# A change to a kernel

A Trainium2 kernel in raw Bass. Each change is traced through the code before it is run; then its result is given, and at the end why.

## The inputs

From the reference program:

~~~python
D_MODEL = 2048
BATCH = 1
SEQ = 256
DEPTH = 1
D_MIX = D_MODEL
D_A = D_MIX // 4
D_B = D_MIX // 4
D_C = D_MIX // 4
D_D = D_MIX // 4
GDN_HEAD_DIM = 128
GDN_HEADS = D_A // GDN_HEAD_DIM
GDN_CONV = 4
GDN_CHUNK = 64
GDN_CHUNK_LOG2 = 6
LRU_BLOCKS = 8
LRU_BLOCK_DIM = D_B // LRU_BLOCKS
LRU_CONV = 4
LRU_C = 8.0
SGU_GROUPS = 4
SGU_GROUP_DIM = D_C // SGU_GROUPS
SGU_CHUNK = 128
SCONV_WIDTH = 3
D_FF = (D_MODEL * 11) // 4
FFN_CONV = 3
IN_SIZES = (D_A, D_A, D_A, D_A, GDN_HEADS, GDN_HEADS, D_B, D_B, 2 * D_C, D_D, D_D, D_D)
N_IN = 4 * D_A + 2 * GDN_HEADS + 2 * D_B + 2 * D_C + 3 * D_D
EPS = 1e-6
HEAD_DIM = 128
ROPE_DIM = HEAD_DIM // 4
ROPE_THETA = 500000.0
BLK = 128
RMS_EPS = 1e-6
DIL_GROUPS = ((128, 1), (512, 4), (2048, 16))
N_DIL_GROUPS = len(DIL_GROUPS)
DIL_HEADS = 4
DIL_WIDTH = N_DIL_GROUPS * DIL_HEADS * HEAD_DIM
DIL_OUT = DIL_HEADS * HEAD_DIM
DIFF_HEADS = 4
DIFF_QK = DIFF_HEADS * 2 * HEAD_DIM
DIFF_OUT = DIFF_HEADS * 2 * HEAD_DIM
D_FF_2 = 5632
def setup_inputs(seed=0):
    out = dict(first_inputs(seed))
    for name, value in second_inputs(seed + 1).items():
        if name != "x":
            out[name + "_2"] = value
    return out
def setup_inputs(seed=0):
    import zlib
    import numpy as np
    out = dict(_drawn_inputs(seed))
    spreads = {}
    factors = {'lru_ba': 8.0,
     'lru_bx': 8.0,
     'sgu_ln_b': 8.0,
     'ffn_conv_b': 6.243,
     'ffn1_norm_2': 8.0,
     'mix_norm_2': 7.817,
     'dil_q_norm_2': 8.0,
     'dil_k_norm_2': 8.0,
     'diff_q_norm_2': 8.0,
     'diff_k_norm_2': 8.0,
     'diff_lk1_2': 8.0,
     'diff_lk2_2': 3.39,
     'diff_subln_2': 8.0,
     'ffn2_norm_2': 8.0}
    for name, (base, spread) in spreads.items():
        noise = np.random.default_rng([zlib.crc32(name.encode()), seed]).standard_normal(out[name].shape)
        drawn = base * np.exp(spread * noise) if base else spread * noise
        out[name] = jnp.asarray(drawn.astype(out[name].dtype))
    for name, factor in factors.items():
        out[name] = (out[name] * factor).astype(out[name].dtype)
    return out
~~~

## The kernel

This version passes the check below. Parts that the changes do not touch are left out, as marked.

~~~python
from contextlib import ExitStack
import numpy as np
import concourse.bass as bass
from concourse import mybir
F32 = mybir.dt.float32
F32R = mybir.dt.float32r
I32 = mybir.dt.int32
ALU = mybir.AluOpType
ACT = mybir.ActivationFunctionType
AX = mybir.AxisListType.X
P = 128
S = 256
DM = 2048
KT = DM // P
# ... lines 15 to 19 left out
FF_TILES = 5632 // P
PAD = 4
# ... lines 22 to 34 left out
CONSTS = {}
# ... lines 36 to 43 left out
        self.eng, self.sem, self.n = eng, sem, 0
# ... lines 45 to 53 left out
    def __init__(self, bodies, tiles, source, first=None, parts=None, woven=False, full=False):
        self.bodies, self.tiles, self.source, self.full = bodies, tiles, source, full
        self.first, self.parts = first or [0] * len(tiles), parts
# ... lines 57 to 63 left out
    def place(self, core, scaled=False, unscaled=0):
        self.chunk0, self.tile0, self.scaled0 = core.chunk, core.tile, core.scaled - unscaled
        self.full0 = core.fulls
# ... lines 67 to 91 left out
        self.flat, self.at = flat, 0
# ... lines 93 to 101 left out
class Core:
    def __init__(self, nc, ctx, d):
# ... lines 104 to 107 left out
        self.h_mem = self.sb("halves_memory", [P, KT, 2, S], F32)
        self.h = self.over(self.h_at, "moving_halves", KT)
        self.arena_at = nc.sbuf_base
        self.arena = self.sb("arena", [P, ARENA_TILES, S], F32)
# ... lines 112 to 118 left out
        self.sq = self.sb("squares", [P, 2, S], F32)
        self.total = self.sb("squares_total", [P, S], F32)
        self.rs = self.sb("token_scale", [P, S], F32)
# ... lines 122 to 125 left out
        self.scratch = self.sb("stage_scratch", [P, SCRATCH], F32)
        self.acc = self.scale_bank = None
# ... lines 128 to 130 left out
        self.x_loaded = [self.sem(f"x_loaded{g}") for g in range(KT // 4)]
# ... lines 132 to 140 stand in the diff
        self.z_free = self.sem("z_free")
        self.y_scaled = self.sem("y_scaled")
        self.x_ready = self.sem("x_ready")
        self.part_high = self.sem("part_high")
        self.part_low = self.sem("part_low")
        self.squared = self.sem("squared")
        self.squares_used = self.sem("squares_used")
# ... lines 148 to 153 left out
        self.hidden_free = self.sem("hidden_free")
# ... lines 155 to 162 left out
        self.squares = 0
        self.totals = 0
        self.norms = 0
        self.xs = 0
        self.ys = 0
# ... lines 168 to 180 left out
        self.acc = self.ps("acc", [P, 2, 2, S], ctx)
# ... lines 182 to 184 left out
        self.full_sums = self.wide[0][:, :, :].rearrange("p (t b) c -> p t (b c)", t=2)
    def sem(self, name):
        return self.ctx.enter_context(self.nc.semaphore(name))
    def v(self, name, j=0, n=1):
        c = VECTORS[name][0] + j
        return self.vec[:, c:c + n] if isinstance(c, int) else self.vec[:, bass.ds(c, n)]
    def c(self, name):
        c, n = CONSTS[name]
        return self.const[:, c:c + n]
# ... lines 194 to 225 left out
def split_high(core, act, n, slot, nk, k0=0):
# ... lines 227 to 230 left out
def split_low(core, dve, n, slot, nk, k0=0):
# ... lines 232 to 236 left out
def steps(core, eng, prod, split, lo=0, hi=None, following=None, hold=False):
# ... lines 238 to 251 left out
    last = hi - 1 if ends else hi
# ... lines 253 to 259 left out
class Held:
# ... lines 261 to 263 left out
        self.core, self.n, self.slot = core, (16 * (c // SLOTS + 1), c), SLOTS - 1
# ... lines 265 to 267 left out
        core = self.core
# ... lines 269 to 273 left out
    def low_first(self, dve):
        core = self.core
        dve.wait_ge(core.half_high, self.count)
        core.nc.vector.tensor_tensor(core.low[:, self.slot, 0:self.HALF, :].rearrange("p a b -> p (a b)"),
                                     core.raw[:, self.slot, 0:self.HALF * P],
                                     core.high[:, self.slot, 0:self.HALF, :].rearrange("p a b -> p (a b)").bitcast(F32),
                                     ALU.subtract).then_inc(core.half_low, 1)
    def low_second(self, dve):
        split_low(self.core, dve, self.n, self.slot, KG, self.HALF)
def multiply_full(core, pe, prod, operand):
    for k in range(KT):
        if k % KG == 0:
            for t in range(2):
                pe.wait_ge(core.full_loaded[2 * (k // KG) + t], 16 * (prod.full0 + 1))
        pe.wait_ge(core.full_ready, KT * prod.full0 + k + 1)
        for t in range(2):
            u = 2 * (k // KG) + t
            last = core.nc.tensor.matmul(core.full_sums[:, t, 0:S], core.raw[:, u, k % KG * P:(k % KG + 1) * P], operand.full[:, k, :],
# ... lines 292 to 306 stand in the diff
            for pair in range(0, nk, 2):
# ... lines 308 to 314 stand in the diff
    if len(own) == 2 and own[1][0] - own[0][0] == 2:
        if t == 0:
            span = 4 if prod.parts is None else KG
            for k in range(0, KG, span):
                for u in range(2):
                    if k == 0:
                        pe.wait_ge(core.acc_free, i * len(prod.tiles) + (prod.tile0 + u + 1))
# ... lines 322 to 337 left out
        for pair in range(0, nk, 2):
# ... lines 339 to 354 left out
        core.last = core.nc.tensor.matmul(acc[:, t % 2, 0, :], core.low[:, u % SLOTS, k, :],
                                          parts[:, prod.first[t] + k0 + k, 0, :],
                                          start=False, stop=(k0 + k == prod.tiles[t] - 1))
# ... lines 358 to 366 left out
        core.last = core.nc.tensor.matmul(acc[:, t % 2, 0, :], core.low[:, u % SLOTS, k, :],
                                          parts[:, prod.first[t] + k0 + k, 0, :],
                                          start=False, stop=(k0 + k == prod.tiles[t] - 1))
def multiply_all_joined(core, pe, prod, acc, before):
    last = prod.bodies - 1
# ... lines 372 to 374 left out
        multiply(core, pe, prod, acc, last, t, joined=t == len(prod.tiles) - 1)
def last_multiplied(core, eng, prod):
    eng.wait_ge(core.slots_free, SLOTS + prod.chunk0 + prod.bodies * prod.per_body)
def pe_steps(core, pe, prod, acc, lo=0, hi=None, before=None):
# ... lines 379 to 400 left out
def multiply_all(core, pe, prod, acc, before=None):
# ... lines 402 to 420 left out
    last = prod.of_tile(t, i)[-1][0]
# ... lines 422 to 436 left out
def with_previous(core, eng, prod, split, following, hold=False):
# ... lines 438 to 445 left out
def add_squares(core, pool, prod, base, all_but_last_body=False):
    n = len(prod.tiles)
    def add(i, t):
        pool.wait_ge(core.squared, i * n + (base + t + 1))
        if isinstance(i, int) and i * n + t == 0:
            core.nc.gpsimd.tensor_copy(core.total[:, :], core.sq[:, 0, :]).then_inc(core.squares_used, 1)
        else:
            pool.wait_ge(core.squares_used, i * n + (base + t + 2))
            core.nc.gpsimd.tensor_tensor(core.total[:, :], core.total[:, :], core.sq[:, t % 2, :],
                                         ALU.add).then_inc(core.squares_used, 1)
    for t in range(n):
        add(0, t)
    with pool.Fori(1, prod.bodies - all_but_last_body) as i:
        for t in range(n):
            add(i, t)
class TokenScale:
    def __init__(self, core, sum_):
        self.core, self.sum, self.norm = core, sum_, core.norms
        self.var, self.tmp = core.sq[:, 0, :], core.sq[:, 1, :]
        core.norms += 1
    def of_total(self):
        self.total_at = self.core.totals
        self.squares = self.core.squares
        self.core.totals += 1
        self.sum_done = (self.core.summed, self.total_at + 1)
        return self
    def of_total_and_last(self):
# ... lines 473 to 482 stand in the diff
        return self
    def sum_total(self, pe):
        core = self.core
        pe.wait_ge(core.squares_used, self.squares + 2)
        core.nc.tensor.matmul(self.sum, core.c("ones"), core.total[:, :], start=True, stop=True).then_inc(core.summed, 1)
    def sum_total_and_last(self, pe):
        core = self.core
        pe.wait_ge(core.squares_used, self.squares)
        core.nc.tensor.matmul(self.sum, core.c("ones"), core.total[:, :], start=True, stop=False)
        for t in range(2):
            pe.wait_ge(core.squared, self.squares + (t - 1))
            core.nc.tensor.matmul(self.sum, core.c("ones"), core.sq[:, t, :], start=False,
                                  stop=(t == 1)).then_inc(core.squares_used, 1)
    def sum_tile(self, pe, k):
        core = self.core
        pe.wait_ge(core.squared, self.base + k + 1)
        core.nc.tensor.matmul(self.sum, core.c("ones"), self.tiles[:, k, :], start=(k == 0),
                              stop=(k == KT - 1)).then_inc(core.squares_used, 1)
# ... lines 501 to 505 left out
        core = self.core
# ... lines 507 to 509 left out
        core = self.core
# ... lines 511 to 517 left out
    def ready(self, eng):
        eng.wait_ge(self.core.rs_ready, self.norm + 1)
def high_part(core, act, k, src, gain):
    core.nc.scalar.activation(core.h[:, k, 0, :], src, ACT.Copy,
                              scale=1.0 if gain is None else gain).then_inc(core.part_high, 1)
def low_part(core, dve, k, src, gain, base):
    dve.wait_ge(core.part_high, k + (base + 1))
    high = core.h[:, k, 0, :].bitcast(F32)
    if gain is None:
        ins = core.nc.vector.tensor_tensor(core.h[:, k, 1, :], src, high, ALU.subtract)
    else:
        ins = core.nc.vector.scalar_tensor_tensor(core.h[:, k, 1, :], src, gain, high, ALU.mult, ALU.subtract)
    ins.then_inc(core.part_low, 1)
class Given:
    def __init__(self, core, sources):
        self.core, self.sources, self.base = core, sources, core.parts
# ... lines 534 to 540 left out
    def on(self, pe):
        return None if not self.sources else lambda t, k: pe.wait_ge(self.core.part_low, self.base + k + 1)
class Normed:
    def __init__(self, core, gain, how, y=None, y_gain=None, squares=None):
        self.core, self.gain, self.how, self.y, self.y_gain, self.x_squares = core, gain, how, y, y_gain, squares
        self.bank = ps = core.scale_bank
        self.y_scale = TokenScale(core, ps[:, 0, :]).of_total_and_last() if how == "residual" else None
        self.scale = TokenScale(core, ps[:, 1, :])
# ... lines 549 to 560 stand in the diff
        if self.how != "prepared":
            core.parts += KT
            core.squares += KT
# ... lines 564 to 570 stand in the diff
        core = self.core
# ... lines 572 to 586 stand in the diff
                    split_high(core, act, (16, 0), 0, KG, HEAD)
# ... lines 588 to 591 left out
                high_part(core, act, k, core.x[:, k, :], self.g(k))
# ... lines 593 to 616 stand in the diff
            eng.wait_ge(core.squared, self.scale.base + k)
            core.carry_wait(eng)
        op(self.x_squares[:, k, :], core.x[:, k, :]).then_inc(core.squared, 1)
    def dve(self, dve):
        core = self.core
        if self.how == "loaded":
# ... lines 623 to 634 left out
        elif self.how == "residual":
            self.held.low_first(dve)
            self.y_scale.variance(dve)
# ... lines 638 to 657 stand in the diff
    def on(self, pe):
        if self.how == "prepared":
            return lambda t, k: pe.wait_ge(self.core.part_low, self.parts + k + 1) if t == 0 else None
        if self.how == "residual":
            return lambda t, k: pe.wait_ge(self.core.part_low, self.base + k + 1) if t == 0 else None
        def before(t, k):
            if t == 0:
                self.scale.sum_tile(pe, k)
                pe.wait_ge(self.core.part_low, self.base + k + 1)
        return before
# ... lines 668 to 674 stand in the diff
    final = (prod.bodies - 1, n - 1)
    acc = core.acc
    def sync(sp):
        stream(core, sp, prod, following)
    def scalar(act):
# ... lines 680 to 685 stand in the diff
            at_end = isinstance(i, int) and (i, t) == final
            if at_end:
                square(*previous)
                last_multiplied(core, act, prod)
                square_tile(core, act, acc[:, t % 2, 0, :], base, i, n, t)
                act.sem_inc(core.cross_ready, 1)
                continue
            take_cross(core, act, prod, acc, i, t)
            if isinstance(i, int) and i == prod.bodies - 1 and t == 0:
# ... lines 695 to 707 stand in the diff
        multiply_all_joined(core, pe, prod, acc, first(pe) if first else operand.on(pe))
    def gpsimd(pool):
        add_squares(core, pool, prod, base, all_but_last_body=True)
    core.squares += prod.bodies * n
    return Programs(sync=sync, scalar=scalar, vector=vector, tensor=tensor, gpsimd=gpsimd)
def w_in_stage(core, prod, mixers, out, following, zeros):
    nc = core.nc
    acc = core.acc
    operand = Normed(core, "pre_mix", "loaded", squares=mixers.conv)
# ... lines 717 to 772 left out
def product_add_stage(core, prod, factor, following, next_gain=None, first=None, x_in=None):
    nc = core.nc
    n = len(prod.tiles)
    squares, xs, parts = core.squares, core.xs, core.parts
    final = (prod.bodies - 1, n - 1)
    acc = core.acc
# ... lines 779 to 787 left out
        for i, t, previous in with_previous(core, act, prod, split_high, following):
# ... lines 789 to 794 left out
    def vector(dve):
# ... lines 796 to 800 left out
        for i, t, previous in with_previous(core, dve, prod, split_low, following):
# ... lines 802 to 808 left out
            nc.vector.scalar_tensor_tensor(x, y[:, t, :], factor, x, ALU.mult, ALU.add).then_inc(core.x_ready, 1)
# ... lines 810 to 815 left out
    def gpsimd(pool):
        if next_gain:
            add_squares(core, pool, prod, squares)
    core.xs += KT
    if next_gain:
        core.parts += KT
        core.squares += KT
    return Programs(sync=sync, scalar=scalar, vector=vector, tensor=tensor, gpsimd=gpsimd)
# ... lines 824 to 829 stand in the diff
    conv, gelu, g = tail[:, 0:2, :], tail[:, 2, :], tail[:, 3, :]
    operand = operand_of()
    if prod.full:
        operand.held, operand.prod = Held(core, prod), prod
    scale = operand.scale
    base = core.pairs
    def tap(i, t, j):
        return core.v("ffn_conv", i * 3 + (t * FF_TILES * 3 + j))
# ... lines 838 to 847 stand in the diff
    def scalar(act):
        def bias_tile(i, t):
            tile_scaled(core, act, prod, i, t)
            nc.scalar.activation(conv[:, t, :], hidden[:, t, PAD:PAD + S], ACT.Identity, scale=tap(i, t, 2),
# ... lines 852 to 855 left out
        def high(i):
            act.wait_ge(core.product_ready, i + (base + 1))
            nc.scalar.activation(g_parts[:, i, 0, :], g, ACT.Copy).then_inc(core.g_high, 1)
        operand.act(act)
        act.sem_inc(core.cross_ready, 2)
# ... lines 861 to 882 left out
    def vector(dve):
# ... lines 884 to 894 left out
        def low(i):
            dve.wait_ge(core.g_high, i + (base + 1))
# ... lines 897 to 907 stand in the diff
            else:
# ... lines 909 to 937 left out
def swiglu_up_stage(core, prod, operand_of, g_parts, following):
    nc = core.nc
    acc = core.acc
    scratch = Region(core.scratch[:, :])
    hidden, silu, g = scratch.take(2, S), scratch.take(S), scratch.take(S)
    operand = operand_of()
    if prod.full:
        operand.held, operand.prod = Held(core, prod), prod
    scale = operand.scale
    base = core.pairs
    used = core.swiglus * prod.bodies
    core.swiglus += 1
# ... lines 950 to 958 stand in the diff
            scale_tile(core, pool, prod, hidden[:, 1, :], i, 1)
    def scalar(act):
        def activate(i):
            tile_scaled(core, act, prod, i, 0)
            act.wait_ge(core.product_ready, i + base)
            nc.scalar.activation(silu, hidden[:, 0, :], ACT.Silu).then_inc(core.hidden_free, 1)
        def high(i):
            act.wait_ge(core.product_ready, i + (base + 1))
            nc.scalar.activation(g_parts[:, i, 0, :], g, ACT.Copy).then_inc(core.g_high, 1)
        operand.act(act)
        if prod.full:
            act.sem_inc(core.cross_ready, 2)
# ... lines 971 to 993 left out
    def vector(dve):
        def gated(i):
            dve.wait_ge(core.hidden_free, i + (used + 2))
            tile_scaled(core, dve, prod, i, 1)
            nc.vector.tensor_tensor(g, silu, hidden[:, 1, :], ALU.mult).then_inc(core.product_ready, 1)
        def low(i):
# ... lines 1000 to 1011 stand in the diff
# ... lines 1012 to 1040 left out
def start_stage(core, first):
    nc = core.nc
    def sync(sp):
        ones, rest = CONSTS["ones"][0], CONSTS["ones"][0] + P
# ... lines 1045 to 1081 left out
Q, K_, V, LRU_X, LRU_G, SGU_V, SGU_U, SC_C, SC_H, SC_B, Z = (4 * j for j in range(11))
# ... lines 1083 to 1085 left out
UNITS = HEADS * HALVES
HD = 128
CHUNK = 64
# ... lines 1089 to 1101 left out
class Mixers:
    def __init__(self, core, prod, proj, parts):
        self.core, self.nc, self.prod, self.proj = core, core.nc, prod, proj
        self.parts, self.base = parts, core.parts + KT
# ... lines 1106 to 1130 left out
        first = Region(flat[:, 0:LRU_X * (PAD + S)])
# ... lines 1132 to 1134 left out
        egrow, decay, attnT, TT, pt0, pw0 = (rest.take(UNITS, P) for _ in range(6))
        self.lru_r = rest.take(4, S)
        parts_at = core.arena_at + 4 * (PROJ_TILES * (PAD + S) + rest.at)
        parts_at += -parts_at % 32
        assert parts_at + 16 * 2 * 2 * HEADS * 4 <= core.arena_at + ARENA_TILES * S * 4
        self.ba_parts = core.nc.alloc_sbuf_tensor_at("ba_halves", [P, KT, 2, 2 * HEADS], F32R, offset=parts_at)
# ... lines 1141 to 1146 stand in the diff
        self.q_sq, self.k_sq, self.q_var, self.k_var, self.l2_tmp = egrow, decay, attnT, TT, pt0
# ... lines 1148 to 1163 left out
        self.g, self.beta = (core.sb(f"small_{n}", [P, HEADS, HALVES], F32) for n in ("g", "beta"))
# ... lines 1165 to 1170 stand in the diff
        self.p_rs, self.p_cols = small[:, 64:64 + HALVES], small[:, 96:96 + 2 * UNITS]
# ... lines 1172 to 1177 stand in the diff
        return ap.rearrange("p h (a c) -> p (h a) c", a=HALVES)
# ... lines 1179 to 1188 left out
        core = self.core
# ... lines 1190 to 1200 left out
    def tensor(self, pe, h_scale, dots_taken):
        nc, core, s = self.nc, self.core, Slots()
        pa, pb, pm, pn = self.pa, self.pb, self.pm, self.pn
        pw, pt, TT = self.pw, self.pt, self.TT
        qT, kT, vT = self.qT, self.kT, self.vT
        def delta(n):
            half, r = n // 2, n % 2
            return half, slice(CHUNK * r, CHUNK * r + CHUNK)
        def powers(it):
            pe.wait_ge(self.p_ready, it + 1)
# ... lines 1211 to 1228 stand in the diff
            pe.wait_ge(self.state_ready, n + 1)
            for h in range(HEADS):
                last = nc.tensor.matmul(pa[:, h, :], self.wT[:, 2 * h + half, :], self.state[:, h, :],
# ... lines 1232 to 1256 left out
                last = nc.tensor.matmul(out, core.c("ones"), src[:, j, :], start=(j == 0), stop=(j == 3))
# ... lines 1258 to 1261 left out
            nc.tensor.matmul((pa, pb)[i // 2][:, at, :], core.c("ones"), (self.q_sq, self.k_sq)[i // 2][:, at, :],
                             start=True, stop=True).then_inc(self.summed, 1)
# ... lines 1264 to 1296 left out
                last = nc.tensor.matmul(out[:, at, :], core.c("ones"), rhs[:, at, :], start=True, stop=True)
# ... lines 1298 to 1319 left out
        for it in range(ITER):
# ... lines 1321 to 1374 left out
            last = nc.tensor.matmul(pa[:, at, :], core.c("ones"), self.o_squares[:, at, :], start=True, stop=True)
# ... lines 1376 to 1403 left out
    def scalar(self, act):
        nc, core, s = self.nc, self.core, Slots()
        pa, pb, pm, pn = self.pa, self.pb, self.pm, self.pn
        conv, cols = self.conv, self.cols
        gcol, tot, ecol, kgs, bec, left = (cols[:, j, :] for j in range(6))
# ... lines 1409 to 1415 stand in the diff
                                 pb[:, 0:HEADS, 0:CHUNK], ACT.Copy).then_inc(self.o_out, 1)
# ... lines 1417 to 1426 left out
        nc.scalar.activation(self.ba_parts[:, :, 0, :], self.w_ba[:, :, :], ACT.Copy).then_inc(self.ba_high, 1)
        for i in range(4):
            at, sq = slice(2 * i, 2 * i + 2), (self.q_sq, self.k_sq)[i // 2][:, 4 * (i % 2):4 * (i % 2) + 4, :]
# ... lines 1430 to 1548 left out
    def part_high(self, act, k):
# ... lines 1550 to 1554 left out
    def part_low(self, dve, k):
# ... lines 1556 to 1564 left out
    def vector(self, dve):
        nc, core, s = self.nc, self.core, Slots()
        pa, pb, pm, pn = self.pa, self.pb, self.pm, self.pn
        conv, cols, proj = self.conv, self.cols, self.proj
        pt, TT, lru_i, lru_r = self.pt, self.TT, self.lru_i, self.lru_r
# ... lines 1570 to 1588 left out
        def newton(step, y, v, t):
# ... lines 1590 to 1594 left out
            else:
# ... lines 1596 to 1606 stand in the diff
            u_by = self.u_sb.rearrange("p (h a) d -> p h a d", a=HALVES)
# ... lines 1608 to 1610 left out
            nc.vector.tensor_tensor(self.v_new[r][rows, :, :], u_by[rows, :, half, :], pa[rows, 0:HEADS, :],
                                    ALU.subtract).then_inc(self.vn_ready, 1)
# ... lines 1613 to 1748 left out
        for it in range(ITER):
# ... lines 1750 to 1869 left out
        nc, core, s = self.nc, self.core, Slots()
# ... lines 1871 to 1913 left out
class Mixed:
    def __init__(self, core, mixers):
        self.core, self.mixers = core, mixers
        assert core.parts == mixers.base
        core.parts += KT
    def act(self, act):
        for k in range(8, KT):
            if k == 12:
                self.mixers.gate_z(act, 1)
            self.mixers.part_high(act, k)
    def dve(self, dve):
        for k in range(8, KT):
            if k == 12:
                self.mixers.mix_z(dve, 1)
            self.mixers.part_low(dve, k)
    def on(self, pe):
        return lambda t, k: pe.wait_ge(self.core.part_low, self.mixers.base + k + 1)
# ... lines 1931 to 1943 left out
        self.core, self.nc = core, core.nc
# ... lines 1945 to 1954 left out
        nc, core, ang, turns, trig = self.nc, self.core, self.ang, self.turns, self.core.trig
# ... lines 1956 to 1975 left out
        self.nc.tensor.matmul(self.p_dot, self.core.c("ones"), self.dots, start=True, stop=True).then_inc(self.dot_done, 1)
# ... lines 1977 to 1982 left out
        nc, core, trig, lam, exps = self.nc, self.core, self.core.trig, self.core.lam, self.exps
# ... lines 1984 to 1989 left out
class Attention:
    SCALE = HD ** -0.5
    UNITS = [(False, h, a) for h in range(HEADS) for a in range(HALVES)] + \
            [(True, h, a) for h in range(HEADS) for a in range(HALVES)]
    def __init__(self, core, proj, lam, memory):
        self.core, self.nc, self.proj, self.lam = core, core.nc, proj, lam
# ... lines 1996 to 2005 left out
        self.pT, self.stats = scratch.take(2 * GROUPS, P), scratch.take(2, 8)
# ... lines 2007 to 2022 left out
        return sum(2 if self.UNITS[m][0] else 1 for m in range(n + 1))
# ... lines 2024 to 2053 left out
    def sum_squares(self, pe):
        pe.wait_ge(self.sq_ready, 3)
        for h in range(HEADS):
            last = self.nc.tensor.matmul(self.p_s[:, h, :], self.core.c("ones"), self.proj[:, DV + h, :],
                                         start=True, stop=True)
        last.then_inc(self.sum_done, 1)
# ... lines 2060 to 2077 left out
        at = (slice(None), slice(0, self.mats(diff)), slice(0, a + 1), slice(None))
# ... lines 2079 to 2146 left out
        self.core, self.attention, self.parts, self.base = core, attention, parts, core.parts
# ... lines 2148 to 2166 left out
def mix_in_stage(core, prod, operand_of, proj, trig, lam, branch_parts, following):
    nc = core.nc
    kept, squared, summed, var_ready, rooted, own, normed, pool_own, vt_done, vt_out, rotated, swapped = (
# ... lines 2170 to 2173 left out
    xs = core.xs
    acc = core.acc
    var, tmp, swap, root, sq = (core.x[:, 2 * j:2 * j + 2, :] for j in (1, 2, 3, 5, 6))
    sq_high, sq_low, ones = (core.over(core.x_at + 4 * S * j, name, 1)[:, 0, :, :] for j, name in (
        (0, "head_squares_high"), (12, "head_squares_low"), (14, "ones_high")))
    ones = ones[:, 0, 0:P]
# ... lines 2180 to 2182 left out
    operand = operand_of()
    scale = operand.scale
# ... lines 2185 to 2187 left out
    UNITS, LAST_V, DIL_UNITS = len(attention.UNITS), QK_BODIES + V_BODIES, HEADS * HALVES
# ... lines 2189 to 2191 left out
    def pair(m):
# ... lines 2193 to 2415 left out
    acc = core.acc
# ... lines 2417 to 2428 left out
        for i, t, previous in with_previous(core, act, prod, split_high, following):
# ... lines 2430 to 2478 left out
def whole(nc, d, out):
# ... lines 2480 to 2483 left out
    def pair(i, t):
        return 2 * i + t
    with ExitStack() as ctx:
# ... lines 2487 to 2500 left out
        p_out = proj_product("w_out", KT, parts=mixed_parts, woven=True).place(core)
        p_up = Product(FF_TILES, [KT, KT], tiles_of("ffn_up", lambda i, t: i + FF_TILES * t), full=True).place(core, scaled=True)
        p_down = proj_product("ffn_down", KT, FF_TILES, g_parts).place(core)
        p_up1 = gate_up_product(1, full=True).place(core, scaled=True)
# ... lines 2505 to 2511 left out
        def after_gated():
            base = core.pairs - FF_TILES
            return lambda pe: gated_ready(core, pe, base)
        proj = Region(core.arena[:, :, :].rearrange("p k s -> p (k s)")).take(PROJ_TILES, PAD + S)
        core.accumulators(ctx)
# ... lines 2517 to 2528 stand in the diff
                                        core.lam, branch_parts, p_branch)
        branch = branch_stage(core, p_branch, core.arena, y_parts, p_out2, branches, x_back, y_low)
        w_out2 = product_add_stage(core, p_out2, 1.0, p_up2, "ffn2_norm",
                                   lambda pe: lambda t, k: pe.wait_ge(y_low, k + 1) if t == 0 else None, x_back)
        up2 = swiglu_up_stage(core, p_up2, lambda: Normed(core, "ffn2_norm", "prepared"), g_parts, p_down2)
# ... lines 2534 to 2652 left out
~~~

## The check

Each version is built for the chip and then run in the instruction-level simulator with its race detector on. The run must end, and the outputs must be finite and agree with the reference within bounds. A version can fail by a data race, a semaphore race, a deadlock, NaN or inf, wrong values, a read of memory that it has not written, or a refusal by the build. The simulator fills memory that was never written with NaN and refuses most reads of bytes that still belong to an earlier tile.

## Change 1, to the kernel above

~~~diff
--- before.py
+++ after.py
@@ -132,9 +132,9 @@
         self.high_ready = self.sem("high_ready")
         self.low_ready = self.sem("low_ready")
         self.full_loaded = [self.sem(f"full_loaded{s}") for s in range(SLOTS)]
-        self.full_used, self.full_ready, self.pool_squared = (self.sem(n) for n in ("full_used", "full_ready", "pool_squared"))
+        self.full_used, self.full_ready = (self.sem(n) for n in ("full_used", "full_ready"))
+        self.y_gained, self.squares_added = self.sem("y_gained"), self.sem("squares_added")
         self.fulls = 0
-        self.pool_squares = 0
         self.slots_free = self.sem("slots_free")
         self.acc_free = self.sem("acc_free")
         self.cross_ready = self.sem("cross_ready")
@@ -292,15 +292,16 @@
                                          start=(k == 0), stop=(k == KT - 1))
             if k % KG == KG - 1:
                 last.then_inc(core.full_used, 1)
-def take_full(core, dve, prod):
-    dve.wait_ge(core.z_free, prod.scaled0 + 2)
+def scale_full(core, dve, prod, scale, out):
+    scale.ready(dve)
     dve.wait_ge(core.full_used, prod.per_body * (prod.full0 + 1))
-    core.nc.vector.tensor_copy(core.z[:, :, :], core.full_sums[:, :, 0:S]).then_inc(core.acc_free, 2)
+    core.nc.vector.tensor_tensor(out, core.full_sums[:, :, 0:S], core.rs[:, :].unsqueeze(1).to_broadcast([P, 2, S]),
+                                 ALU.mult).then_inc(core.z_free, 2)
 def multiply_after_full(core, pe, prod, acc, operand):
     for t in range(2):
         for u, (_, k0, nk) in prod.of_tile(t, 1):
             if k0 == 0:
-                pe.wait_ge(core.acc_free, prod.tile0 + t + 1)
+                pe.wait_ge(core.acc_free, 2 + prod.tile0 + t + 1)
             if u == 3:
                 pe.wait_ge(core.half_low, prod.halves)
             pe.wait_ge(core.low_ready, prod.per_body + prod.chunk0 + u + 1)
@@ -308,7 +309,7 @@
                 multiply_pair(core, prod, acc, t, u, pair, k0, operand.on(pe))
             core.last.then_inc(core.slots_free, 1)
             if u == 1:
-                operand.scale.sum_total(pe)
+                operand.sum_squares(pe)
 def multiply(core, pe, prod, acc, i, t, before=None, beside=None, joined=False):
     pe.wait_ge(core.acc_free, i * len(prod.tiles) + (prod.tile0 + t + 1))
     own = prod.of_tile(t, i)
@@ -473,10 +474,6 @@
         self.squares = self.core.squares
         self.sum_done = (self.core.squares_used, self.squares + 2)
         return self
-    def of_pool_total(self):
-        self.of_total()
-        self.squares += KT
-        return self
     def of_tiles(self, base, tiles):
         self.base, self.tiles = base, tiles
         self.sum_done = (self.core.squares_used, base + KT + 2)
@@ -549,12 +546,12 @@
         if how == "prepared":
             self.scale.of_total()
         elif how == "residual":
-            self.scale.of_pool_total()
-            self.full, self.fulls = core.arena[:, 2 * KT:3 * KT, :], core.fulls
+            self.scale.of_tiles(core.squares, squares)
+            self.full = core.arena[:, 2 * KT:3 * KT, :]
         else:
             self.scale.of_tiles(core.squares, squares)
         self.base, self.xs, self.ys = core.parts, core.xs, core.ys
-        self.squares0, self.pool_squares0 = core.squares, core.pool_squares
+        self.squares0 = core.squares
         self.parts = core.parts - KT
     def passed(self):
         core = self.core
@@ -564,7 +561,6 @@
         if self.how == "residual":
             core.xs += KT
             core.ys += KT
-            core.pool_squares += KT // 2
     def g(self, k):
         return self.core.v(self.gain, k)
     def act(self, act):
@@ -572,15 +568,22 @@
         if self.how == "residual":
             self.held.high(act)
             self.y_scale.root(act)
+            core.nc.scalar.activation(self.y(KT - 2), self.y(KT - 2), ACT.Copy,
+                                      scale=core.v(self.y_gain, KT - 2)).then_inc(core.y_gained, 1)
             for k in range(KT):
                 act.wait_ge(core.x_ready, self.xs + k + 1)
                 core.nc.scalar.activation(self.full[:, k, :], core.x[:, k, :], ACT.Copy, scale=self.g(k)).then_inc(core.full_ready, 1)
-                if k % 2 == 0:
-                    core.nc.scalar.activation(self.x_squares[:, k, :], core.x[:, k, :], ACT.Square).then_inc(core.squared, 2)
-                else:
-                    high_part(core, act, k // 2, core.x[:, k // 2, :], self.g(k // 2))
-            for k in range(KT // 2, KT):
-                high_part(core, act, k, core.x[:, k, :], self.g(k))
+                if k in (5, 7, 9, 11):
+                    self.square_pair(k - 5)
+                if k == 13:
+                    self.high_parts(act, 0)
+            self.high_parts(act, 4)
+            self.high_parts(act, 8)
+            self.square_pair(8)
+            self.square_pair(10)
+            self.high_parts(act, 12)
+            self.square_pair(12)
+            self.square_pair(14)
         if self.how == "loaded":
             for k in range(KT):
                 if k == HEAD:
@@ -593,24 +596,30 @@
                 if k // 4 % 2:
                     self.square(act, k, lambda sq, x: core.nc.scalar.activation(sq, x, ACT.Square))
             split_high(core, act, (16, 3), 3, KG)
-    def pool(self, pool):
-        if self.how != "residual":
-            return
+    def square_pair(self, k):
         core = self.core
-        sq, total = self.x_squares, core.total[:, :]
-        for k in range(1, KT, 2):
-            pool.wait_ge(core.x_ready, self.xs + k + 1)
-            core.nc.gpsimd.tensor_tensor(sq[:, k, :], core.x[:, k, :], core.x[:, k, :], ALU.mult).then_inc(core.pool_squared, 1)
-            pool.wait_ge(core.squared, self.squares0 + k + 1)
-            if k == 1:
-                pool.wait_ge(core.pool_squared, self.pool_squares0 + 1)
-                core.nc.gpsimd.tensor_tensor(total, sq[:, 0, :], sq[:, 1, :], ALU.add).then_inc(core.squares_used, 2)
-                continue
-            pool.wait_ge(core.squares_used, self.squares0 + k + 1)
-            core.nc.gpsimd.tensor_tensor(total, total, sq[:, k - 1, :], ALU.add).then_inc(core.squares_used, 1)
-            pool.wait_ge(core.pool_squared, self.pool_squares0 + k // 2 + 1)
-            pool.wait_ge(core.squares_used, self.squares0 + k + 2)
-            core.nc.gpsimd.tensor_tensor(total, total, sq[:, k, :], ALU.add).then_inc(core.squares_used, 1)
+        core.nc.scalar.activation(self.x_squares[:, k:k + 2, :], core.x[:, k:k + 2, :], ACT.Square).then_inc(core.squared, 2)
+    def high_parts(self, act, k):
+        core = self.core
+        act.wait_ge(core.full_ready, KT * self.prod.full0 + k + 4)
+        core.nc.scalar.activation(core.h[:, k:k + 4, 0, :], self.full[:, k:k + 4, :], ACT.Copy).then_inc(core.part_high, 4)
+    def low_parts(self, dve, k):
+        core = self.core
+        dve.wait_ge(core.part_high, self.base + k + 4)
+        core.nc.vector.tensor_tensor(core.h[:, k:k + 4, 1, :], self.full[:, k:k + 4, :], core.h[:, k:k + 4, 0, :].bitcast(F32),
+                                     ALU.subtract).then_inc(core.part_low, 4)
+    def add_squares(self, dve, to, more, n, after=None):
+        core = self.core
+        if after is not None:
+            dve.wait_ge(core.squares_added, 4 * self.prod.full0 + after)
+        core.nc.vector.tensor_tensor(self.x_squares[:, to:to + n, :], self.x_squares[:, to:to + n, :],
+                                     self.x_squares[:, more:more + n, :], ALU.add).then_inc(core.squares_added, 1)
+    def sum_squares(self, pe):
+        core = self.core
+        pe.wait_ge(core.squares_added, 4 * self.prod.full0 + 4)
+        for k in range(2):
+            last = core.nc.tensor.matmul(self.scale.sum, core.c("ones"), self.x_squares[:, k, :], start=(k == 0), stop=(k == 1))
+        last.then_inc(core.squares_used, KT)
     def square(self, eng, k, op):
         core = self.core
         if k and k % 4 == 0:
@@ -638,20 +647,26 @@
             self.held.low_second(dve)
             self.y_scale.refine(dve)
             self.y_scale.ready(dve)
-            for k in range(KT + 1):
-                if k < KT:
-                    core.nc.vector.scalar_tensor_tensor(self.y(k), self.y(k), core.v(self.y_gain, k), core.rs[:, :],
-                                                        ALU.mult, ALU.mult).then_inc(core.y_scaled, 1)
-                if k:
-                    dve.wait_ge(core.y_scaled, self.ys + k)
-                    core.nc.vector.tensor_tensor(core.x[:, k - 1, :], core.x[:, k - 1, :], self.y(k - 1),
-                                                 ALU.add).then_inc(core.x_ready, 1)
-            for k in range(KT):
-                if k == KT // 2:
-                    take_full(core, dve, self.prod)
-                if k == 0:
-                    dve.wait_ge(core.x_ready, self.xs + KT)
-                low_part(core, dve, k, core.x[:, k, :], self.g(k), self.base)
+            dve.wait_ge(core.y_gained, (KT - 1) * (self.prod.full0 + 1))
+            groups = [(0, 1), (1, 1)] + [(k, 2) for k in range(2, KT, 2)]
+            for j in range(len(groups) + 1):
+                if j < len(groups):
+                    k, n = groups[j]
+                    core.nc.vector.tensor_tensor(self.y(k, n), self.y(k, n), core.rs[:, :].unsqueeze(1).to_broadcast([P, n, S]),
+                                                 ALU.mult).then_inc(core.y_scaled, n)
+                if j:
+                    k, n = groups[j - 1]
+                    dve.wait_ge(core.y_scaled, self.ys + k + n)
+                    core.nc.vector.tensor_tensor(core.x[:, k:k + n, :], core.x[:, k:k + n, :], self.y(k, n),
+                                                 ALU.add).then_inc(core.x_ready, n)
+            dve.wait_ge(core.squared, self.squares0 + 8)
+            self.add_squares(dve, 0, 4, 4)
+            for k in range(0, KT, 4):
+                self.low_parts(dve, k)
+            dve.wait_ge(core.squared, self.squares0 + KT)
+            self.add_squares(dve, 8, 12, 4)
+            self.add_squares(dve, 0, 8, 4, after=2)
+            self.add_squares(dve, 0, 2, 2, after=3)
     def start(self, pe):
         if self.how == "residual":
             self.y_scale.sum_total_and_last(pe)
@@ -668,7 +683,7 @@
     def after_first(self, pe):
         if self.how == "prepared":
             self.scale.sum_total(pe)
-def plain_product_stage(core, prod, operand, out, following, first=None):
+def plain_product_stage(core, prod, operand, out, following, gain, first=None):
     nc = core.nc
     n = len(prod.tiles)
     base = core.squares
@@ -680,6 +695,8 @@
         def square(i, t):
             taken(core, act, prod, i, t)
             square_tile(core, act, out(i, t), base, i, n, t)
+        def times_gain(i, t):
+            nc.scalar.activation(out(i, t), out(i, t), ACT.Copy, scale=core.v(gain, i * n + t)).then_inc(core.y_gained, 1)
         if operand:
             operand.act(act)
         for i, t, previous in with_previous(core, act, prod, split_high, following, hold=True):
@@ -695,13 +712,15 @@
                 nc.scalar.preload_act_table(ACT.Abs_reciprocal_sqrt)
             if previous:
                 square(*previous)
+                times_gain(*previous)
     def vector(dve):
         if operand:
             operand.dve(dve)
         for i, t in steps(core, dve, prod, split_low, following=following, hold=True):
             if isinstance(i, int) and (i, t) == final:
                 dve.wait_ge(core.squared, base + prod.bodies * n)
-                nc.vector.tensor_copy(out(i, t), acc[:, t % 2, 0, :]).then_inc(core.acc_free, 1)
+                nc.vector.tensor_scalar(out(i, t), acc[:, t % 2, 0, :], core.v(gain, i * n + t), None,
+                                        ALU.mult).then_inc(core.acc_free, 1)
             else:
                 take_tile(core, dve, prod, acc, out(i, t), i, t)
     def tensor(pe):
@@ -824,6 +843,7 @@
 def conv_ffn_up_stage(core, prod, operand_of, g_parts, following):
     nc = core.nc
     biased_ready, conv_ready, own = core.sem("ffn_biased_ready"), core.sem("ffn_conv_ready"), core.sem("ffn_own")
+    pad_zero = core.sem("ffn_pad_zero")
     acc = core.acc
     hidden = Region(core.scratch[:, :]).take(2, PAD + S)
     tail = core.arena[:, 2 * FF_TILES:2 * FF_TILES + 4, :]
@@ -838,10 +858,9 @@
     def sync(sp):
         stream(core, sp, prod, following)
     def gpsimd(pool):
-        nc.gpsimd.memset(hidden[:, :, 0:PAD], 0.0)
-        operand.pool(pool)
+        nc.gpsimd.memset(hidden[:, :, 0:PAD], 0.0).then_inc(pad_zero, 1)
         scale.ready(pool)
-        with pool.Fori(0, prod.bodies) as i:
+        with pool.Fori(1, prod.bodies) as i:
             for t in range(2):
                 pool.wait_ge(conv_ready, i * 2 + (t + 1))
                 scale_tile(core, pool, prod, hidden[:, t, PAD:PAD + S], i, t)
@@ -897,11 +916,14 @@
             nc.vector.tensor_tensor(g_parts[:, i, 1, :], g, g_parts[:, i, 0, :].bitcast(F32),
                                     ALU.subtract).then_inc(core.g_low, 1)
         dve.sem_inc(conv_ready, 2)
+        dve.sem_inc(core.acc_free, 2)
         operand.dve(dve)
         for i, t in steps(core, dve, prod, split_low, 1, 2):
             if t == 0:
                 scale.variance(dve)
                 scale.refine(dve)
+                dve.wait_ge(pad_zero, 1)
+                scale_full(core, dve, prod, scale, hidden[:, :, PAD:PAD + S])
             take_for_scaling(core, dve, prod, acc, i, t)
             if t == 0:
                 convolve(0, 0)
@@ -950,9 +972,8 @@
     def sync(sp):
         stream(core, sp, prod, following)
     def gpsimd(pool):
-        operand.pool(pool)
         scale.ready(pool)
-        with pool.Fori(0, prod.bodies) as i:
+        with pool.Fori(int(prod.full), prod.bodies) as i:
             pool.wait_ge(core.hidden_free, i + (used + 1))
             scale_tile(core, pool, prod, hidden[:, 0, :], i, 0)
             pool.wait_ge(core.g_low, i + base)
@@ -1000,12 +1021,16 @@
             dve.wait_ge(core.g_high, i + (base + 1))
             nc.vector.tensor_tensor(g_parts[:, i, 1, :], g, g_parts[:, i, 0, :].bitcast(F32),
                                     ALU.subtract).then_inc(core.g_low, 1)
+        if prod.full:
+            dve.sem_inc(core.acc_free, 2)
         operand.dve(dve)
         if prod.full:
             for i, t in steps(core, dve, prod, split_low, 1, 2):
                 if t == 0:
                     scale.variance(dve)
                     scale.refine(dve)
+                    dve.wait_ge(core.hidden_free, used + 1)
+                    scale_full(core, dve, prod, scale, hidden[:, :, :])
                 take_for_scaling(core, dve, prod, acc, i, t)
                 if t == 1:
                     gated(0)
@@ -1141,6 +1166,7 @@
         self.g_diag, self.b_diag, self.kbg, self.kg, self.vb = kbg, kg, kbg, kg, vb
         self.egrow, self.decay, self.attnT, self.TT = egrow, decay, attnT, TT
         self.pw, self.pt = (pw0, egrow), (pt0, decay)
+        self.pw_packed, self.pt_packed = ([self.packed(ap) for ap in pair] for pair in (self.pw, self.pt))
         self.wT, self.u_sb, self.oT = pw0, pt0, decay
         self.v_new = kbg[:, 0:HEADS, :], kbg[:, HEADS:2 * HEADS, :]
         self.o_squares, self.o_mean, self.o_n, self.o_tmp = egrow, TT, pw0, pt0
@@ -1165,6 +1191,7 @@
         self.lru_c = core.sb("small_lru_c", [P, 4], F32)
         self.var, self.tmp, self.root = core.sq[:, 0, :], core.sq[:, 1, :], core.total[:, :]
         self.pa, self.pb, self.pn = core.wide[0], core.wide[1], core.scale_bank
+        self.pa_packed, self.pb_packed = self.packed(self.pa[:, :, :]), self.packed(self.pb[:, :, :])
         self.pm = core.narrow[:, :, :].rearrange("p (j b) c -> p j (b c)", b=2)
         small = self.pm[:, :, :].rearrange("p a c -> p (a c)")
         self.p_ba = small[:, 0:8 * HEADS].rearrange("p (a g) -> p a g", a=HALVES)
@@ -1172,6 +1199,15 @@
         self.p_stat = self.pb[:, 4:8, :].rearrange("p (j b) c -> p j (b c)", b=2)
     def tiles(self, at, n=4):
         return self.proj[:, at:at + n, PAD:PAD + S]
+    @staticmethod
+    def packed(ap):
+        return ap.rearrange("p u c -> p (u c)")[:, 0:UNITS * CHUNK].rearrange("p (u c) -> p u c", c=CHUNK)
+    @staticmethod
+    def block(ap, u, r):
+        at = slice(CHUNK * r, CHUNK * r + CHUNK)
+        return ap[at, u, at]
+    def power(self, full, packed, it, u, r):
+        return self.block(full[0], u, r) if it == 0 else packed[it % 2][CHUNK * r:CHUNK * r + CHUNK, u, :]
     def body_in(self, eng, tile):
         tile_scaled(self.core, eng, self.prod, tile // 2, 1)
     def by_unit(self, ap):
@@ -1211,18 +1247,24 @@
             pe.wait_ge(self.tt_ready, it + 1)
             if it:
                 pe.wait_ge(self.pt_ready, it)
-            old = it % 2
             for u in range(UNITS):
-                last = nc.tensor.matmul(pa[:, u, :], pt[old][:, u, :], pw[old][:, u, :], start=True, stop=True)
+                for r in range(2):
+                    p, pT = self.power(pw, self.pw_packed, it, u, r), self.power(pt, self.pt_packed, it, u, r)
+                    last = nc.tensor.matmul(self.pa_packed[CHUNK * r:CHUNK * r + CHUNK, u, :], pT, p, start=True, stop=True)
             last.then_inc(self.pp_done, 1)
             if it < ITER - 1:
                 for u in range(UNITS):
-                    last = nc.tensor.matmul(pb[:, u, :], pw[old][:, u, :], pt[old][:, u, :], start=True, stop=True)
+                    for r in range(2):
+                        p, pT = self.power(pw, self.pw_packed, it, u, r), self.power(pt, self.pt_packed, it, u, r)
+                        last = nc.tensor.matmul(self.pb_packed[CHUNK * r:CHUNK * r + CHUNK, u, :], p, pT, start=True, stop=True)
                 last.then_inc(self.ppt_done, 1)
         def times_power(it):
             pe.wait_ge(self.p_ready, it + 2)
             for u in range(UNITS):
-                last = nc.tensor.matmul(pa[:, u, :], pw[1 - it % 2][:, u, :], TT[:, u, :], start=True, stop=True)
+                for r in range(2):
+                    last = nc.tensor.matmul(self.pa_packed[CHUNK * r:CHUNK * r + CHUNK, u, :],
+                                            self.power(pw, self.pw_packed, it + 1, u, r), self.block(TT, u, r),
+                                            start=True, stop=True)
             last.then_inc(self.tt_done, 1)
         def state_part(n):
             half, rows = delta(n)
@@ -1409,7 +1451,7 @@
         beta8 = self.beta[:, :, :].rearrange("p h a -> p (h a)")
         def next_power(it):
             act.wait_ge(self.pp_done, it + 1)
-            nc.scalar.activation(self.pw[1 - it % 2], pa[:, :, :], ACT.Copy).then_inc(self.p_ready, 1)
+            nc.scalar.activation(self.pw_packed[1 - it % 2], self.pa_packed, ACT.Copy).then_inc(self.p_ready, 1)
         def take_o(n):
             act.wait_ge(self.o_done, n + 1)
             nc.scalar.activation(self.oT.rearrange("p (h a) c -> p h (a c)", a=HALVES)[:, :, n * CHUNK:(n + 1) * CHUNK],
@@ -1596,11 +1638,14 @@
                 own.add(nc.vector.scalar_tensor_tensor(y, t, 1.5, y, ALU.add, ALU.mult))
         def next_pt(it):
             dve.wait_ge(self.ppt_done, it + 1)
-            nc.vector.tensor_copy(pt[1 - it % 2], pb[:, :, :]).then_inc(self.pt_ready, 1)
+            nc.vector.tensor_copy(self.pt_packed[1 - it % 2], self.pb_packed).then_inc(self.pt_ready, 1)
         def add_power(it):
             dve.wait_ge(self.tt_done, it + 1)
             dve.wait_ge(self.tt_ready, it + 1)
-            nc.vector.tensor_tensor(TT, pa[:, :, :], TT, ALU.add).then_inc(self.tt_ready, 1)
+            for r in range(2):
+                at = slice(CHUNK * r, CHUNK * r + CHUNK)
+                last = nc.vector.tensor_tensor(TT[at, :, at], self.pa_packed[at, :, :], TT[at, :, at], ALU.add)
+            last.then_inc(self.tt_ready, 1)
         def new_values(n):
             half, r = n // 2, n % 2
             rows = slice(CHUNK * r, CHUNK * r + CHUNK)
@@ -2517,12 +2562,12 @@
         begin = start_stage(core, p_in)
         mixers = Mixers(core, p_in, proj, mixed_parts)
         w_in = w_in_stage(core, p_in, mixers, lambda i, t: proj[:, 2 * i + t, PAD:PAD + S], p_out, proj[:, :, 0:PAD])
-        w_out = plain_product_stage(core, p_out, Mixed(core, mixers), lambda i, t: core.arena[:, 2 * i + t, :], p_up)
-        up = conv_ffn_up_stage(core, p_up, lambda: Normed(core, "pre_ffn", "residual", lambda k: core.arena[:, k, :], "post_mix",
+        w_out = plain_product_stage(core, p_out, Mixed(core, mixers), lambda i, t: core.arena[:, 2 * i + t, :], p_up, "post_mix")
+        up = conv_ffn_up_stage(core, p_up, lambda: Normed(core, "pre_ffn", "residual", lambda k, n=1: core.arena[:, k:k + n, :], "post_mix",
                                                               core.arena[:, KT:2 * KT, :]),
                                g_parts, p_down)
-        down = plain_product_stage(core, p_down, None, lambda i, t: core.h_mem[:, 2 * i + t, 1, :], p_up1, after_gated())
-        up1 = swiglu_up_stage(core, p_up1, lambda: Normed(core, "ffn1_norm", "residual", lambda k: core.h_mem[:, k, 1, :],
+        down = plain_product_stage(core, p_down, None, lambda i, t: core.h_mem[:, 2 * i + t, 1, :], p_up1, "post_ffn", after_gated())
+        up1 = swiglu_up_stage(core, p_up1, lambda: Normed(core, "ffn1_norm", "residual", lambda k, n=1: core.h_mem[:, k:k + n, 1, :],
                                                           "post_ffn", core.arena[:, KT:2 * KT, :]), g_parts, p_down1)
         down1 = product_add_stage(core, p_down1, 0.5, p_in2, "mix_norm", after_gated())
         mix_in, branches = mix_in_stage(core, p_in2, lambda: Normed(core, "mix_norm", "prepared"), core.arena, core.trig,
~~~

### Trace

1. Hunks in order.
   - Semaphores: `pool_squared` goes; `y_gained` and `squares_added` come.
   - `take_full` becomes `scale_full` (full_sums, rs, hidden, `z_free`). `multiply_after_full` shifts its `acc_free` wait by 2 and calls `sum_squares`.
   - `Normed`: `of_tiles` replaces `of_pool_total`; `pool` goes, and the `act` and `dve` bodies are regrouped over x_squares, full, h, y and x.
   - `plain_product_stage` applies the gain to y.
   - Conv and SwiGLU stages with a full product: Pool loops start at 1, `sem_inc(core.acc_free, 2)`; `pad_zero` in the conv stage.
   - `Mixers`: powers run on 64x64 diagonal blocks packed in pa, pb, pw, pt.
   - Call sites: gain names and `y(k, n)`.

2. Count of `y_gained`. The final tile takes `continue` before `times_gain`, so only previous tiles 0 to 13 are gained in the loop, which is 14 increments. `Normed.act` gains `self.y(KT - 2)`, giving 15. Tile 15 gets its gain in `tensor_scalar(out(i, t), acc[...], core.v(gain, ...))`. The wait is `(KT - 1) * (self.prod.full0 + 1)`: 15 for the first full product and 30 for the second. Every tile is gained once. Is the square taken before the gain? `square(*previous)` precedes `times_gain(*previous)` on one in-order engine, and tile 15's square reads PSUM. The statistic keeps its ungained y.

3. y and x groups. Groups are (0,1), (1,1), (2,2) ... (14,2): 9 groups, 16 increments of `y_scaled` and 16 of `x_ready`. At j=1 the wait is ys+1 and at the last j it is ys+16; each awaited group was issued earlier on the same queue, so none waits on a later one. ACT's `x_ready` waits of xs+k+1 are all reachable.

4. Could ACT and DVE wait on each other? ACT goes through root, tile 14's gain, then k=0 to 15 with pairs 0, 2, 4, 6 at k=5, 7, 9, 11. `squared` then stands at squares0+8. High parts 0 to 3 follow at k=13, then 4, 8, pairs 8 and 10, high 12, pairs 12 and 14. DVE finishes all x before waiting squares0+8, then needs `part_high` base+4, +8, +12, +16, then squares0+16. Root waits for DVE's `var_ready`, which DVE gives before it waits for root; after that ACT needs only `x_ready` and its own `full_ready`. No cycle forms.

5. Sum tree. x_squares[0:4] += [4:8]; [8:12] += [12:16]; after=2, [0:4] += [8:12]; after=3, [0:2] += [2:4]. PE sums columns 0 and 1 after `4 * full0 + 4`. All sixteen tiles enter once. The last matmul adds KT to `squares_used`, and `of_tiles` waits `base + KT + 2`. The offset of 2 agrees with the Pool's wait `i * n + (base + t + 2)`, where t=1 needs one add past base+2. The count closes.

6. High and low parts. `full` is x times gain in fp32; high is its F32R copy, and low is full minus high. `high_parts` waits `KT * full0 + k + 4` on `full_ready`. In the second residual stage y is h_mem[:, k, 1, :], the bytes `low_parts` overwrites. All reads of y by the DVE adds are covered by their `x_ready` increments, which ACT waits for before it gives the `part_high` that `low_parts` waits for, and ACT's y(14) gain was waited for. Closed.

7. `acc_free`. Acc has two halves, and tile T waits T+1 with 2 given at the start. `take_full` gave 2 late; now DVE gives 2 before the operand work, and PE waits tile0+3 and tile0+4. The suspicion: the Trainium skill's PSUM page says a sequencer instruction does not wait for earlier engine work to complete, so might this increment precede the previous stage's last take? DVE has then passed `squared, base + bodies * n`, which needs ACT's squares, including the wait for tile 14's take. Only the last take can be outstanding. With it outstanding the value is tile0+1+2 = tile0+3, so t=0 may go. It writes acc[:, 0], while the outstanding take reads acc[:, 1], another 2 KiB bank. For t=1, tile0+4 requires that take. The result is right in either order.

8. `scale_full`. It waits rs and `full_used`, reads full_sums [P,2,256] from PSUM with rs broadcast from SBUF (one PSUM input, legal), and writes hidden [P,2,256]. `z_free` gains 2, as two Pool `scale_tile` calls gave. Pool's i=1 wait for tile (1,0) needs tile0+5, reached only by that take. In the conv stage `pad_zero` orders the Pool's memset before DVE's work, and Pool's i=1 waits `conv_ready` 3 and 4. In SwiGLU, `hidden_free` used+1 guards body 0, and Pool at i=1 waits used+2 and g_low base+1. hidden[:, 1] for body 0 formerly waited `g_low` base, an increment of DVE itself. Closed.

9. Does the statistic deadlock? `scale.variance` waits for PE's sum at u==1 of t=0. That needs `squares_added`, produced in `operand.dve` ahead of `steps`, and low chunks which the previous stage's `steps` splits for `following`; its body is partly left out, and the sum was placed at this point before. No new dependency on a later DVE instruction appears.

10. Packed powers. UNITS*CHUNK = 512 fp32, one bank in pa and one in pb. At it=0 `power` reads blocks of pw[0] and pt[0]; `next_power(0)` writes packed[1]; `times_power(0)` reads packed[1]. At it=1 ACT writes packed[0] over pw0 after `pp_done` 2, past the it=0 readers on PE. A middle trip it=2 reads packed[0], written at it=1. The last trip skips pt. pa is rewritten only after `p_ready` it+2, then after `tt_ready`.

11. Are the two row tiles a bank conflict? r=0 writes partitions 0-63, r=1 writes 64-127, each from its own rows. The Trainium skill's PSUM page reports that collisions are per bank and 32-partition quadrant, so these are apart; it also quotes AWS's stricter wording for row tiles. start=True clears bits only in its own quadrants, and nothing accumulates. `add_power` touches diagonal blocks only. Off-diagonal blocks of TT keep their starting value; the old full products served two independent 64-token chunks, so those blocks of the powers were zero. The lines that fill TT are left out.

12. Weighing. Counts, orders and shapes agree in each changed place. The riskiest new access is PE's t=0 write to acc after the early `acc_free` increment; the line that closes it is `pe.wait_ge(core.acc_free, 2 + prod.tile0 + t + 1)`, together with the bank choice `t % 2`. What remains is how the checker views that increment and the row tiles in one bank. The forecast is a pass.

Verdict before the run: it passes the check (chance of passing: 77 in 100).

### Result

The version passed the check. It also gave the right result on a Trainium2 chip.

## Why change 1 passed

A near version failed with a data race:

~~~text
RaceCondition: Single-core race (core 0)
READ(stage_scratch) without proper synchronization with prior op WRITE(stage_scratch) which is Pool instruction #87, but this READ is only synchronized with Pool instructions through #86.
Prior Instruction I-14634 :  PL Memset out=[dt.float32@stage_scratch_set:[[1040, 128], [260, 2], [1, 4]]] mode=Const constant=0 
[cut]
~~~

From that version to this one:

~~~diff
--- before.py
+++ after.py
@@ -844,4 +844,5 @@
     nc = core.nc
     biased_ready, conv_ready, own = core.sem("ffn_biased_ready"), core.sem("ffn_conv_ready"), core.sem("ffn_own")
+    pad_zero = core.sem("ffn_pad_zero")
     acc = core.acc
     hidden = Region(core.scratch[:, :]).take(2, PAD + S)
@@ -858,5 +859,5 @@
         stream(core, sp, prod, following)
     def gpsimd(pool):
-        nc.gpsimd.memset(hidden[:, :, 0:PAD], 0.0)
+        nc.gpsimd.memset(hidden[:, :, 0:PAD], 0.0).then_inc(pad_zero, 1)
         scale.ready(pool)
         with pool.Fori(1, prod.bodies) as i:
@@ -922,4 +923,5 @@
                 scale.variance(dve)
                 scale.refine(dve)
+                dve.wait_ge(pad_zero, 1)
                 scale_full(core, dve, prod, scale, hidden[:, :, PAD:PAD + S])
             take_for_scaling(core, dve, prod, acc, i, t)
~~~

The place that nearly broke is the pad of `hidden` in `conv_ffn_up_stage`. Pool zeroes `hidden[:, :, 0:PAD]`. While Pool also scaled body 0, its `scale_tile` followed the memset on Pool's queue, so a wait on Pool's scaled tiles likely covered the memset too. The change starts Pool's loop at 1 and lets DVE write body 0 with `scale_full(core, dve, prod, scale, hidden[:, :, PAD:PAD + S])`. DVE's own increment of `z_free` says nothing of Pool.

In the near version the memset has no `.then_inc`. The message names it: `PL Memset`, two runs of 4 floats 260 apart, which is PAD at a pitch of PAD + S, is Pool instruction #87, and the READ is synchronised only through #86. The message as cut does not name the reader; it is likely the first convolution of body 0.

The version that passes adds `.then_inc(pad_zero, 1)` and `dve.wait_ge(pad_zero, 1)` before `scale_full`. ACT's reads of `hidden` start at PAD in the printed line, and later readers follow that DVE write. The rule, that another engine's write needs a semaphore that covers that instruction, comes from the message and the language of the kernel.

The trace in hindsight. The forecast was right. Step 8 decided it: "In the conv stage `pad_zero` orders the Pool's memset before DVE's work". It did not say that Pool instructions after the memset, likely those of the removed body 0, had given this order before. Step 12 ranked another access as riskiest.

Step 7 holds: the wait on `squared` shows all 16 squares, tile 15's from PSUM, and ACT's square of tile 14 needs that tile's take through `taken`, so only the last take can be outstanding. The bank argument stands.

Steps 9 and 11 rest partly on left-out lines, the body of `steps` and the filling of TT. The result settles the doubts about the row tiles, the early `acc_free` increment and TT's off-diagonal blocks, in the simulator and in the chip's result.

To carry over. When an engine's first trip of a loop moves to another engine, list every earlier write on the old engine's queue that the old trip's increment also covered, here likely a pad memset, and look for a semaphore that now carries it to the new readers.
